# A change to a kernel

A Trainium2 kernel in raw Bass. Each change is traced through the code before it is run; then its result is given, and at the end why.

## The inputs

From the reference program:

~~~python
D_MODEL = 1024
BATCH = 1
SEQ = 256
DEPTH = 1
MEM_LEN = 256
GLA_HEADS = 4
GLA_DK = 64
GLA_DV = 128
GLA_RANK = 16
GLA_TAU = 16.0
GLA_CHUNK = 64
GLA_QK = GLA_HEADS * GLA_DK
GLA_V = GLA_HEADS * GLA_DV
FOX_HEADS = 4
FOX_HD = 128
FOX_W = FOX_HEADS * FOX_HD
FOX_BLOCK = 128
MEM_HEADS = 4
MEM_HD = 128
MEM_W = MEM_HEADS * MEM_HD
N_BRANCH = 3
BRANCH_W = 512
D_FF = -(-8 * D_MODEL // (3 * 256)) * 256
EPS = 1e-6
IN_SIZES = (GLA_QK, GLA_QK, GLA_V, GLA_V, GLA_RANK,
            FOX_W, FOX_W, FOX_W, FOX_HEADS,
            MEM_W,
            N_BRANCH * D_MODEL)
IN_WIDTH = sum(IN_SIZES)
IN_OFFSETS = tuple(int(o) for o in np.cumsum(IN_SIZES)[:-1])
DEPTH_2 = 2
N_MIXERS = 2
NORM_EPS = 1e-6
NEG = -1e30
D_FF_2 = 4 * D_MODEL
RET_HEADS = 4
RET_DK = D_MODEL // RET_HEADS
RET_DV = 2 * RET_DK
RET_CHUNK = 128
RET_THETA = 10000.0
RET_IN = 2 * RET_HEADS * RET_DK + 2 * RET_HEADS * RET_DV
MOBA_HEADS = 8
MOBA_DH = D_MODEL // MOBA_HEADS
MOBA_BLOCK = 256
def setup_inputs(seed=0):
    out = dict(first_inputs(seed))
    for name, value in second_inputs(seed + 1).items():
        if name != "x":
            out[name + "_2"] = value
    return out
def setup_inputs(seed=0):
    import zlib
    import numpy as np
    out = dict(_drawn_inputs(seed))
    spreads = {}
    factors = {'g_gla_out': 35.448,
     'b_fox_f': 26.056,
     'g_fox_q': 104.588,
     'g_fox_k': 107.333,
     'g_mem': 8.0,
     'g_mem_q': 8.0,
     'g_mem_k': 8.0,
     'ln_mlp_post_1_2': 21.488,
     'b_gla_a': 3.072,
     'g_ffn': 8.0,
     'ln_mix_post_0_2': 42.184,
     'ln_mlp_pre_0_2': 37.408,
     'ln_mlp_post_0_2': 40.816,
     'ln_mix_pre_1_2': 3.489,
     'ln_mix_post_1_2': 44.016,
     'ln_mix_pre_0_2': 4.31,
     'ln_mlp_pre_1_2': 8.0}
    for name, (base, spread) in spreads.items():
        noise = np.random.default_rng([zlib.crc32(name.encode()), seed]).standard_normal(out[name].shape)
        drawn = base * np.exp(spread * noise) if base else spread * noise
        out[name] = __import__('jax').numpy.asarray(drawn.astype(out[name].dtype))
    for name, factor in factors.items():
        out[name] = (out[name] * factor).astype(out[name].dtype)
    return out
~~~

## The kernel

This version passes the check below. Parts that the changes do not touch are left out, as marked.

~~~python
from contextlib import ExitStack
import numpy as np
import concourse.bass as bass
from concourse import mybir
F32 = mybir.dt.float32
F32R = mybir.dt.float32r
U32 = mybir.dt.uint32
EXP_AND_LN = 6
ALU = mybir.AluOpType
ACT = mybir.ActivationFunctionType
AX = mybir.AxisListType
P = 128
TOK = 256
D = 1024
DK = D // P
C = 512
EPS = 1e-6
# ... lines 18 to 22 left out
HD = 128
RING = 4
# ... lines 25 to 28 left out
def plan():
    G, U, kts = {}, {}, []
    def unit(name, widths):
        U[name] = len(U)
        G[name] = len(kts)
        kts.extend(widths)
# ... lines 35 to 64 left out
G, U, KTS = plan()
NG = len(KTS)
UNITS = list(U)
GEND = {n: (G[UNITS[k + 1]] if k + 1 < len(UNITS) else NG) for k, n in enumerate(UNITS)}
def plan_drain():
    drain, count = {}, {"act": 0, "dve": 0}
    for n in UNITS:
        by = "dve" if n.startswith(("gate", "branch", "wout", "ffd", "reto", "down", "mobao")) else "act"
# ... lines 73 to 76 left out
TOGETHER = [("branch_gla1", "branch_fox1"), ("wout0", "wout1"), ("mobao0", "mobao1")]
def reads(name, t):
    for a, b in TOGETHER:
# ... lines 80 to 85 stand in the diff
BRANCH_ROW = {"gla": 0, "fox": 1, "mem": 2}
def plan_aux():
    plan, used = {}, [0] * 4
    def use(name, banks, first=0):
        for b, bank in enumerate(banks):
# ... lines 91 to 145 left out
    use("x5T", [0, 1, 2, 3])
    for n in range(8):
# ... lines 148 to 153 stand in the diff
    i = np.arange(P)[None, :]
    same = (s // 64) == (i // 64)
# ... lines 156 to 173 left out
def rotary_tables():
# ... lines 175 to 184 left out
    tiles = lambda a: a.reshape(2, P, -1).transpose(1, 0, 2)
# ... lines 186 to 218 left out
def build(nc, wstream, x_in, mem_in, cpack, gpack, wsmall, w_a2, b_a, b_fox, b_gate, post, rett, mobat, dmask, out):
    ctx = ExitStack()
    with ctx:
# ... lines 222 to 229 left out
        xTh = at("xTh", [P, DK, TOK], 104, F32R)
        xTl = at("xTl", [P, DK, TOK], 112, F32R)
# ... lines 232 to 242 left out
        MQ = at("MQ", [P, 2, C], R + 28)
        GQK = at("GQK", [P, 2, C], R + 32)
        FQ = at("FQ", [P, 2, C], R + 24)
        FK = at("FK", [P, 2, C], R + 28)
# ... lines 247 to 250 left out
        GV = at("GV", [P, 2, C], R + 44)
# ... lines 252 to 260 left out
        mqT = at("mqT", [P, 4, TOK], R + 52)
# ... lines 262 to 271 left out
        go = at("go", [P, 2, C], R + 72)
# ... lines 273 to 286 left out
        RG = at("RG", [P, 4, 2, C], R + 48)
# ... lines 288 to 291 left out
        rge = at("rge", [P, 2, C], 127)
# ... lines 293 to 299 left out
        BQ = at("BQ", [P, 2, 2, C], R)
        BK = at("BK", [P, 2, 2, C], R + 8)
# ... lines 302 to 304 left out
        bqT = at("bqT", [P, 8, TOK], R + 24)
        bkT = at("bkT", [P, 8, TOK], R + 32)
# ... lines 307 to 313 left out
        def K(name, a=0, b=None):
            o, w = CONST[name]
            return cst[:, o + a:o + (w if b is None else b)]
# ... lines 317 to 319 left out
        def S(name, a=0, b=None):
            o, w = SCAL[name]
            return sc[:, o + a:o + (w if b is None else b)]
        ident = K("ident")
        sems = {}
        def sem(name):
            if name not in sems:
                sems[name] = ctx.enter_context(nc.semaphore(name))
            return sems[name]
# ... lines 329 to 332 left out
        half_done = sem("half_done")
# ... lines 334 to 340 left out
        def wait_unit(eng, name, t):
            if t == 0:
                eng.wait_ge(half_done, U[name] + 1)
            else:
                eng.wait_ge(gran_used, GEND[name])
        def wait_drained(eng, name, t):
            eng.wait_ge(drained[DRAIN[name][0]], reads(name, t))
        def ss_count(p, n, t):
            return 2 * t + n + 1 if p == "p4" else 2 * n + t + 1
        def bank(name, t):
            return ps[2 * (U[name] % 2) + t][:, :]
        def wait_aux(eng, name, b=0):
            k, n = AUX[(name, b)]
            eng.wait_ge(aux_ready[k], n)
            return aux[k]
# ... lines 356 to 358 left out
        def free(ins, name, b=0):
            return ins.then_inc(aux_free[AUX[(name, b)][0]], 1)
# ... lines 361 to 383 left out
                    sp.dma_start(out_rows[:, t, n * C:(n + 1) * C], x[:, t, n * C:(n + 1) * C]).then_inc(sem("out_done"), 16)
            sp.wait_ge(sem("out_done"), 64)
# ... lines 386 to 404 stand in the diff
            pool.dma_start(wsm[:, :, :], wsmall).then_inc(sem("small_in"), 16)
            pool.dma_start(wa2[:, :], w_a2).then_inc(sem("small_in"), 16)
            pool.dma_start(brow[:, :], b_a).then_inc(sem("small_in"), 16)
            pool.dma_start(S("b_fox"), b_fox.broadcast_to([P, 4])).then_inc(sem("small_in"), 16)
            pool.wait_ge(sem("cst_in"), 16)
# ... lines 410 to 416 stand in the diff
            for e in range(3):
                nc.gpsimd.tensor_tensor(gla_e[:, 1 + e, :, :], gla_e[:, 1 + e, :, :],
                                        GQK[:, :, 0:256] if e == 0 else GQK[:, :, 256:512],
                                        ALU.mult).then_inc(sem("gla_in"), 1)
            pool.wait_ge(sem("gg_rec"), 1)
            wait_drained(pool, "gg", 1)
# ... lines 423 to 438 stand in the diff
                    if k >= 2:
                        wait_drained(pool, GATES[k - 2], 1)
                    c0 = BRANCH_ROW[b] * D + n * C
                    pool.dma_start(grow[:, (k % 2) * C:(k % 2 + 1) * C], b_gate[:, c0:c0 + C].broadcast_to([P, C]))\
                        .then_inc(sem(f"bias{k % 2}"), 16)
            power("x1", 2)
            def swiglu(n, count):
                pool.wait_ge(sem("lsig_ready"), count + 2)
                gup = gu[:, n % 2, :, 0:256]
                nc.gpsimd.tensor_tensor(gup, gup, gu[:, n % 2, :, 256:512], ALU.mult).then_inc(sem("ff_prod"), 1)
                pool.wait_ge(sem("ff_prod"), count + 1)
                pool.wait_ge(sem("ff_rec"), count + 1)
                nc.gpsimd.tensor_tensor(gup, gup, fe[:, n % 2, :, :], ALU.mult).then_inc(sem("ff_h"), 1)
# ... lines 452 to 459 left out
            for h in range(4):
                wait_drained(pool, f"ret{8 + h}", 1)
                pool.wait_ge(sem("rg_rec"), h + 1)
                nc.gpsimd.tensor_tensor(RG[:, h, :, :], RG[:, h, :, :], rge[:, :, :], ALU.mult).then_inc(sem("rg_silu"), 1)
# ... lines 464 to 466 left out
            pool.dma_start(grow[:, :], post[0:1, :].broadcast_to([P, D])).then_inc(sem("post_in"), 16)
            def after_mix(p, xk, nxt):
                for t in range(2):
                    pool.wait_ge(sem(f"{p}_var"), t + 1)
                    nc.gpsimd.tensor_tensor(S(f"{p}_rstd", t, t + 1), S(f"{p}_var", t, t + 1),
                                            K("minus_half"), ALU.pow).then_inc(sem(f"{p}_rstd"), 1)
                if nxt is not None:
                    pool.wait_ge(drained["dve"], nxt[1])
                    pool.dma_start(grow[:, :], post[nxt[0]:nxt[0] + 1, :].broadcast_to([P, D])).then_inc(sem("post_in"), 16)
                    power(xk, 2)
            def squares(m):
                def one(n, count):
                    pool.wait_ge(drained["act"], 2 * count + (DRAIN[f"up{m}_0"][1] + 2))
                    h = hrow[:, n % 2, :, :]
                    nc.gpsimd.tensor_tensor(h, h, h, ALU.mult).then_inc(sem(f"h{m}_rows"), 1)
# ... lines 482 to 492 left out
            def rope(k, unit, rows, key):
# ... lines 494 to 497 left out
                for m, (half, f) in enumerate(((0, cos), (1, sin), (1, cos), (0, sin))):
                    nc.gpsimd.tensor_tensor(btmp[:, m, :, :, :], halves[half], f, ALU.mult).then_inc(sem("rope_part"), 1)
                pool.wait_ge(sem("rope_part"), 4 * k + 4)
                nc.gpsimd.tensor_tensor(halves[0], btmp[:, 0, :, :, :], btmp[:, 1, :, :, :], ALU.subtract).then_inc(sem("rope_half"), 1)
                nc.gpsimd.tensor_tensor(halves[1], btmp[:, 2, :, :, :], btmp[:, 3, :, :, :], ALU.add).then_inc(sem(key), 1)
                pool.wait_ge(sem("rope_half"), k + 1)
                pool.wait_ge(sem(key), k // 2 + 1)
# ... lines 505 to 511 left out
        def _(pe):
# ... lines 513 to 521 left out
            def granule(slot, lo_value, th, tl, kts, pair, first, last, read_out):
                pe.wait_ge(lo_ready, lo_value)
                for t in range(2):
                    if first:
                        read_out(t)
                    mm = half_granule(slot, th, tl, kts, pair, t, first, last)
# ... lines 528 to 537 stand in the diff
                return range(k0, k0 + KTS[g])
            def product(name, operand, before=None, leave=0):
                th, tl = operand
                for g in range(G[name], GEND[name] - leave):
                    if before and g - G[name] in before:
                        before[g - G[name]]()
                    granule(g % RING, g + 1, th, tl, kts_of(name, g), U[name] % 2, g == G[name], g == GEND[name] - 1,
                            bank_read(name))
            def tile_by_tile(steps, before, steps0=None, ready=None):
# ... lines 547 to 576 left out
            def turn_rows(name, rows, b):
                turn(name, b, [(kk * TOK + t * P, rows[:, t, (2 * b + kk) * P:(2 * b + kk + 1) * P])
                               for kk in range(2) for t in range(2)])
# ... lines 580 to 603 left out
            product("mk", (memTh, memTl), before={0: lambda: wait_operand("memT", (0, 1)), 1: turn_x})
# ... lines 605 to 637 left out
            for name, mat in (("cum", "chunk_upto"), ("suf", "chunk_after")):
                o = open_aux(name)
                for t in range(2):
                    mm = nc.tensor.matmul(o[:, t * 256:(t + 1) * 256], K(mat), gla_e[:, 0, t, :], start=True, stop=True)
                done(mm, name)
            o = open_aux("dec")
            for pr in range(2):
                for t in range(2):
# ... lines 646 to 655 stand in the diff
            product("gg", (xTh, xTl))
            wait_read(pe, "gqT")
# ... lines 658 to 668 left out
            wait_drained(pe, "gv", 1)
# ... lines 670 to 705 left out
            def turn_probs(name, h, pr, key, causal=False):
                pe.wait_ge(sem(key), 2 * h + 2)
# ... lines 708 to 716 left out
            wait_operand("mqT", range(2))
# ... lines 718 to 804 left out
            with pe.Fori(1, 5) as i:
                for n in (1, 2):
                    ff_unit(n, i)
# ... lines 808 to 814 stand in the diff
                return go_on
            product("ffd0", (ffTh, ffTl), before={q: ff_ready(q) for q in range(6)})
            product("ffd1", (ffTh, ffTl), leave=RING)
            tile_by_tile(steps_of(["ffd1"], (ffTh, ffTl)), {(1, 1): next_tile("x2T", x, added("ffd1"), 0)})
            begin(["ret0", "ret1"], "x2T", x, added("ffd1"))
            product("ret2", (xTh, xTl))
            def turn_rot(name, rows, key, j):
                pe.wait_ge(sem(key), j + 1)
# ... lines 823 to 857 left out
            product("ret8", (xTh, xTl))
            ret_out(2)
            ret_out(3)
            product("ret9", (xTh, xTl))
            product("ret10", (xTh, xTl))
            def turn_ret(h):
                pe.wait_ge(sem("ry_rows"), 2 * h + 2)
# ... lines 865 to 872 stand in the diff
                    if 1 <= h < 3:
                        turn_ret(h + 1)
                    wait_operand(f"ryT{h}", range(2))
                return go_on
            product("reto0", (ryTh, ryTl), before={h: ret_half0(h) for h in range(4)})
            tile_by_tile(steps_of(["reto1"], (ryTh, ryTl)), {(1, 2): next_tile("x3T", x, rows_ready("x3"), 0)})
            def mlp(m, xname, after):
                begin([f"up{m}_0", f"up{m}_1"], f"{xname}T", x, rows_ready(xname))
# ... lines 881 to 906 left out
                def before(q):
# ... lines 908 to 918 left out
            product("moba2", (xTh, xTl))
            def turn_moba(name, rows, key, j):
                pe.wait_ge(sem(key), j + 1)
                for b in range(2):
                    turn_rows(f"{name}{j}", rows[:, j, :, :], b)
            turn_moba("bqT", BQ, "bq_rot", 0)
            turn_moba("bkT", BK, "bk_rot", 0)
            product("moba3", (xTh, xTl))
            wait_operand("bqT0", range(2))
# ... lines 928 to 937 stand in the diff
                wait_operand("bqT1", range(2))
                wait_operand("bkT1", range(2))
                for h in range(4):
                    scores("bsc", h, bqT, bkT, 4)
            product("moba5", (xTh, xTl), before={1: second_scores})
# ... lines 943 to 945 left out
            wait_drained(pe, "moba4", 1)
# ... lines 947 to 959 left out
        def _(act):
# ... lines 961 to 971 left out
            def split(g, i=None):
                if g >= NG:
                    return
                slot, nk = g % RING, KTS[g]
                land, used = 16 * (g // RING + 1), g + 1 - RING
                act.wait_ge(landed[slot], land if i is None else i * 16 + land)
                if g >= RING:
                    act.wait_ge(gran_used, used if i is None else i * RING + used)
                nc.scalar.activation(Wh[:, slot, 0:nk, :], raw[:, slot, 0:nk, :], ACT.Copy).then_inc(hi_ready, 1)
            def unit(name, read_out=None, *urgent):
                for g in range(G[name], GEND[name] - 1):
                    split(g + RING)
                if read_out:
                    read_out()
                for step in urgent:
                    step()
# ... lines 988 to 994 stand in the diff
                                             scale=S(f"{key}_rstd", t, t + 1)).then_inc(drained["act"], 1)
                return go
            def high(name, b, dst, kts, gain=None):
                o = wait_aux(act, name, b)
                if gain is None:
                    nc.scalar.activation(dst[:, kts[0]:kts[-1] + 1, :], o[:, 0:TOK * len(kts)], ACT.Copy)\
                        .then_inc(sem(f"{name}_hi"), 1)
                    return
                for j, kt in enumerate(kts):
                    nc.scalar.activation(dst[:, kt, :], o[:, j * TOK:(j + 1) * TOK], ACT.Copy,
                                         scale=gcol(gain, kt)).then_inc(sem(f"{name}_hi"), 1)
            def high_tile(name, t, dst, gain=None):
                for b in (2 * t, 2 * t + 1):
                    o = wait_aux(act, name, b)
                    k0 = 4 * (b - 2 * t)
                    if gain is None:
                        nc.scalar.activation(dst[:, k0:k0 + 4, t * P:(t + 1) * P], o[:, :].rearrange("p (k t) -> p k t", t=P),
                                             ACT.Copy).then_inc(sem(f"{name}_hi"), 1)
                        continue
                    for j in range(4):
                        nc.scalar.activation(dst[:, k0 + j, t * P:(t + 1) * P], o[:, j * P:(j + 1) * P], ACT.Copy,
                                             scale=gcol(gain, k0 + j)).then_inc(sem(f"{name}_hi"), 1)
# ... lines 1017 to 1028 left out
            def square(scratch, src, total, signal, count, scale=1.0):
                if squared:
                    act.wait_ge(*squared.pop())
                nc.scalar.activation(scratch, src, ACT.Square, scale=scale, accum_out=total).then_inc(signal, 1)
                squared.append((signal, count))
            def square_sums(key, rows_of, scratch):
                for t in range(2):
                    square(scratch, rows_of[:, t, :], S(f"{key}_ss", t, t + 1), sem(f"{key}_ss"), t + 1)
# ... lines 1037 to 1049 left out
            nc.scalar.activation(wsmh[:, :, :], wsm[:, :, :], ACT.Copy).then_inc(sem("wsm_hi"), 1)
# ... lines 1051 to 1067 left out
            link(nc.scalar.activation(gla_e[:, 2, :, :], gla_e[:, 1, :, :], ACT.Exp, scale=-1.0))
            nc.scalar.activation(gla_e[:, 3, :, :], gla_e[:, 2, :, :], ACT.Ln, bias=1.0).then_inc(sem("gla_l"), 1)
            unit("gqk", rows("gqk", lambda t: GQK[:, t, :], "x0"))
            tau = 1.0 / 16.0
            o = wait_aux(act, "cum")
            nc.scalar.activation(gla_e[:, 1, :, :], o[:, :], ACT.Exp, scale=tau)
            free(nc.scalar.activation(gla_e[:, 2, :, :], o[:, :], ACT.Exp, scale=-tau), "cum")
            o = wait_aux(act, "suf")
# ... lines 1076 to 1090 stand in the diff
                    nc.scalar.activation(GG[:, t, :], bank("gg", t), ACT.Copy,
                                         scale=S("x0_rstd", t, t + 1)).then_inc(drained["act"], 1)
                wait_drained(act, "gg", 1)
# ... lines 1094 to 1096 left out
            unit("fq", rows("fq", lambda t: FQ[:, t, :], "x0"))
# ... lines 1098 to 1124 left out
            def gate_log(b, n, tiles=(0, 1)):
                def go():
# ... lines 1127 to 1140 left out
            def fq_turned():
                act.wait_ge(sem("q_gains"), 2)
# ... lines 1143 to 1180 left out
            def ff(n, i=None):
# ... lines 1182 to 1186 left out
                for t in range(2):
                    if t == 0:
                        act.wait_ge(half_done, count + (U["ffn0"] + 1))
                    else:
                        act.wait_ge(gran_used, GEND[name] if i is None else i * RING + GEND[name])
                    o = bank(name, t)
                    nc.scalar.activation(fe[:, n % 2, t, :], o[:, 0:256], ACT.Abs,
                                         scale=S("x1_rstd", t, t + 1)).then_inc(sem("ff_abs"), 1)
                    nc.scalar.activation(gu[:, n % 2, t, :], o[:, :], ACT.Copy,
                                         scale=S("x1_rstd", t, t + 1)).then_inc(drained["act"], 1)
                act.wait_ge(sem("ff_abs"), count * 2 + 2)
                nc.scalar.activation(fe[:, n % 2, :, :], fe[:, n % 2, :, :], ACT.Exp, scale=-1.0).then_inc(sem("ff_exp"), 1)
                act.wait_ge(sem("ff_exp"), count + 1)
                nc.scalar.activation(fe[:, n % 2, :, :], fe[:, n % 2, :, :], ACT.Ln, bias=1.0).then_inc(sem("log_ready"), 1)
                split(GEND[name] - 1 + RING, i)
                act.wait_ge(sem("lsig_ready"), count + 2)
                nc.scalar.activation(fe[:, n % 2, :, :], fe[:, n % 2, :, :], ACT.Exp).then_inc(sem("ff_rec"), 1)
            def ff_high(n, i=None):
                k, use = AUX[(f"ffT{n}", 0)]
                act.wait_ge(aux_ready[k], use if i is None else i + use)
# ... lines 1207 to 1213 stand in the diff
            ff(2)
            ff_high(1)
            with act.Fori(1, 5) as i:
# ... lines 1217 to 1226 stand in the diff
            wait_drained(act, "ffd1", 1)
            square_sums("x2", x, junk2[:, :])
            for j in range(2):
                unit(f"ret{j}", rows(f"ret{j}", lambda t: RQ[:, t, j * C:(j + 1) * C], "x2"))
            unit("ret2", rows("ret2", lambda t: RK[:, t, 0:C], "x2"))
            def rq_turned(j):
                for b in range(2):
                    o = wait_aux(act, f"rqT{j}", b)
                    nc.scalar.activation(rqT[:, 4 * j + 2 * b:4 * j + 2 * b + 2, :], o[:, :], ACT.Copy)\
# ... lines 1236 to 1241 left out
            def gate_rows(h):
                def go():
                    act.wait_ge(sem("rk_rot"), 2)
                    if h:
                        act.wait_ge(sem("rg_silu"), h)
                    for t in range(2):
                        wait_unit(act, f"ret{8 + h}", t)
                        o = bank(f"ret{8 + h}", t)
                        nc.scalar.activation(rge[:, t, :], o[:, :], ACT.Abs, scale=S("x2_rstd", t, t + 1))
                        nc.scalar.activation(RG[:, h, t, :], o[:, :], ACT.Copy,
                                             scale=S("x2_rstd", t, t + 1)).then_inc(drained["act"], 1)
                    if h < 3:
                        gate_log_rows(h)
                return go
            def gate_log_rows(h):
                wait_drained(act, f"ret{8 + h}", 1)
                log_part(rge[:, :, :])
            def ret_rows(h):
                for t in range(2):
                    o = wait_aux(act, f"ro{h}", t)
# ... lines 1262 to 1268 stand in the diff
            ret_rows(1)
            unit("ret8", gate_rows(0))
            sigmoid(rge[:, :, :], 13, sem("rg_rec"))
            ret_rows(2)
            ret_rows(3)
            unit("ret9", gate_rows(1))
            sigmoid(rge[:, :, :], 14, sem("rg_rec"))
            unit("ret10", gate_rows(2))
            sigmoid(rge[:, :, :], 15, sem("rg_rec"))
            def ry_high(h):
                for b in range(2):
                    k, use = AUX[(f"ryT{h}", b)]
# ... lines 1281 to 1288 stand in the diff
                    ry_high(h + 1)
                if h < 3:
                    split(G["reto0"] + h + RING)
            def down_squares(p, name, n, tiles=(0, 1)):
                for t in tiles:
                    wait_unit(act, name, t)
                    square(junk[:, 0:C], bank(name, t), S(f"{p}_ss", 2 * t + n, 2 * t + n + 1), sem(f"{p}_ss"), ss_count(p, n, t),
                           scale=D ** -0.5)
            down_squares("p2", "reto0", 0)
            split(G["reto0"] + 3 + RING)
            cross(GEND["reto1"], "x3T", "mpre0", lambda t: down_squares("p2", "reto1", 1, (t,)))
            def mlp(m, xname, p, after, gain):
                act.wait_ge(sem(f"{xname}_rows"), 4)
                square_sums(xname, x, junk[:, :])
                def up(n, i=None):
# ... lines 1304 to 1306 left out
                    for t in range(2):
                        if t == 0:
                            act.wait_ge(half_done, count + (U[f"up{m}_0"] + 1))
                        else:
                            act.wait_ge(gran_used, GEND[name] if i is None else i * RING + GEND[name])
                        nc.scalar.activation(hrow[:, n % 2, t, :], bank(name, t), ACT.Relu,
                                             scale=S(f"{xname}_rstd", t, t + 1)).then_inc(drained["act"], 1)
                    split(GEND[name] - 1 + RING, i)
                def h_high(n, i=None):
                    dst = hTh[:, :, :].rearrange("p (n b k) t -> p n b k t", b=2, k=2)
                    for b in range(2):
                        k, use = AUX[(f"h{m}T{n % 2}", b)]
                        use += (n - n % 2) // 2
# ... lines 1320 to 1326 stand in the diff
                with act.Fori(1, 4) as i:
                    up(0, i)
# ... lines 1329 to 1333 left out
                for g in range(G[f"down{m}_0"] + 1, GEND[f"down{m}_0"] - 1):
# ... lines 1335 to 1349 left out
            def bq_turned(j):
                for b in range(2):
                    o = wait_aux(act, f"bqT{j}", b)
                    free(nc.scalar.activation(bqT[:, 4 * j + 2 * b:4 * j + 2 * b + 2, :], o[:, :], ACT.Copy,
                                              scale=float(HD) ** -0.5), f"bqT{j}", b)
# ... lines 1355 to 1393 left out
        def _(dve):
# ... lines 1395 to 1399 left out
            def split(g, i=None):
                if g >= NG:
                    return
                slot, nk = g % RING, KTS[g]
                dve.wait_ge(hi_ready, g + 1 if i is None else i * RING + (g + 1))
                nc.vector.tensor_tensor(Wl[:, slot, 0:nk, :], raw[:, slot, 0:nk, :], Wh[:, slot, 0:nk, :].bitcast(F32),
                                        ALU.subtract).then_inc(lo_ready, 1)
            def unit(name, read_out=None, *urgent):
                for g in range(G[name], GEND[name] - 1):
                    split(g + RING)
                if read_out:
                    read_out()
                for step in urgent:
                    step()
                split(GEND[name] - 1 + RING)
# ... lines 1415 to 1446 left out
            def cross(g, name, gain, rows):
                rows(0)
                split(g)
                low_tile(name, 0, xTl, xTh, gain)
# ... lines 1451 to 1454 left out
                low_tile(name, 1, xTl, xTh, gain)
            def per_kt(o, n):
                return o[:, 0:n * TOK].rearrange("p (k t) -> p k t", t=TOK)
# ... lines 1458 to 1469 stand in the diff
                    .then_inc(sem("lsig_ready"), 1)
            def x_stats(k):
                power_in(k, 2, D, 2)
            def turned(name, b, dst, scale=None):
                o = wait_aux(dve, name, b)
                if scale is None:
                    free(nc.vector.tensor_copy(dst, o[:, :]), name, b)
                else:
                    free(nc.vector.tensor_scalar(dst, o[:, :], scale, None, ALU.mult), name, b)
# ... lines 1479 to 1487 left out
            power_in("mem", 2, D, 2)
# ... lines 1489 to 1491 left out
            nc.vector.tensor_scalar(S("gmq_s"), gcol("g_mq"), float(HD) ** -0.5, None, ALU.mult).then_inc(sem("q_gains"), 1)
            nc.vector.tensor_scalar(S("gfq_s"), gcol("g_fq"), float(HD) ** -0.5, None, ALU.mult).then_inc(sem("q_gains"), 1)
            x_stats("x0")
            unit("mk")
            head_sums("mk")
# ... lines 1497 to 1503 stand in the diff
                for t in range(2):
                    i = nc.vector.scalar_tensor_tensor(out=S("ffz", 4 * t, 4 * t + 4), in0=o[:, 32 * t + 16:32 * t + 20],
                                                       scalar=S("x0_rstd", t, t + 1), in1=S("b_fox"), op0=ALU.mult, op1=ALU.add)
                    if t == 1:
                        free(i, "small")
# ... lines 1509 to 1512 left out
                nc.vector.tensor_scalar(S("nlf"), S("lf"), -1.0, None, ALU.mult).then_inc(sem("nlf"), 1)
# ... lines 1514 to 1560 left out
            def normed(k, h, pr, rec, total, widths):
                link(nc.vector.reciprocal(rec(0, 2), total(0, 2)))
                for t in range(2):
                    v = pr[:, h % 4, t, 0:widths[t]]
                    nc.vector.tensor_scalar(v, v, rec(t, t + 1), None, ALU.mult).then_inc(sem(f"{k}_prob"), 1)
# ... lines 1566 to 1570 left out
            def gate_rows(b, n):
                def go():
                    k = 3 * n + BRANCHES.index(b)
                    dve.wait_ge(sem(f"bias{k % 2}"), 16 * (k // 2 + 1))
                    for t in range(2):
                        wait_unit(dve, f"gate_{b}{n}", t)
                        nc.vector.scalar_tensor_tensor(out=gate[b][:, t, :], in0=bank(f"gate_{b}{n}", t),
                                                       scalar=S("x0_rstd", t, t + 1), in1=grow[:, (k % 2) * C:(k % 2 + 1) * C],
                                                       op0=ALU.mult, op1=ALU.add).then_inc(sem("gate_z"), 1)
                    for t in (0, 1) if (b, n) != ("mem", 0) else (0,):
                        gate_lsig(b, n, t)
                return go
# ... lines 1583 to 1587 left out
            def branch_rows(b, n):
                def go(tiles=(0, 1)):
                    dve.wait_ge(sem("gate_rec"), 3 * n + BRANCHES.index(b) + 1)
                    for t in tiles:
# ... lines 1592 to 1596 left out
                        if b != "mem":
# ... lines 1598 to 1600 left out
                            nc.vector.tensor_tensor(m, m, gate[b][:, t, :], ALU.add).then_inc(sem("merged"), 1)
# ... lines 1602 to 1658 left out
            def add_rows(name, n):
                def go(tiles=(0, 1)):
                    for t in tiles:
                        wait_unit(dve, name, t)
                        v = x[:, t, n * C:(n + 1) * C]
                        nc.vector.tensor_tensor(v, bank(name, t), v, ALU.add).then_inc(drained["dve"], 1)
# ... lines 1665 to 1675 left out
            def ff_low(n, i=None):
                k, use = AUX[(f"ffT{n}", 0)]
                count = n if i is None else i * 2 + n
                dve.wait_ge(sem("ffT_hi"), count + 1)
                lo = ffTl[:, :, :].rearrange("p (n k) t -> p n k t", k=2)
                hi = f32(ffTh).rearrange("p (n k) t -> p n k t", k=2)
                nc.vector.tensor_tensor(lo[:, count, :, :], per_kt(aux[k], 2), hi[:, count, :, :], ALU.subtract)\
                    .then_inc(aux_free[k], 1)
            ff(0)
            ff(1)
            ff_low(0)
            ff(2)
            ff_low(1)
            with dve.Fori(1, 5) as i:
# ... lines 1690 to 1699 stand in the diff
                split(g + RING)
            cross(GEND["ffd1"], "x2T", "pre0", lambda t: add_rows("ffd1", 1)((t,)))
            x_stats("x2")
            dve.wait_ge(sem("rtab_in"), 16)
            def rotate(rows, j, key):
                def go():
                    wait_drained(dve, f"ret{j + (2 if key == 'rk_rot' else 0)}", 1)
# ... lines 1707 to 1715 left out
                    nc.vector.tensor_tensor(xs, xs, ts, ALU.add).then_inc(sem(key), 1)
                    dve.wait_ge(sem(key), j + 1)
# ... lines 1718 to 1735 left out
            def ry_rows(h):
                dve.wait_ge(sem("rg_silu"), h + 1)
                for t in range(2):
                    nc.vector.scalar_tensor_tensor(out=RO[:, t, h, :], in0=RO[:, t, h, :],
                                                   scalar=S("ro_rstd", 2 * h + t, 2 * h + t + 1), in1=RG[:, h, t, :],
                                                   op0=ALU.mult, op1=ALU.mult).then_inc(sem("ry_rows"), 1)
            def ry_low(h):
                for b in range(2):
                    k, _ = AUX[(f"ryT{h}", b)]
                    dve.wait_ge(sem("ryT_hi"), 2 * h + b + 1)
                    kt = 4 * h + 2 * b
                    nc.vector.tensor_tensor(ryTl[:, kt:kt + 2, :], per_kt(aux[k], 2), f32(ryTh)[:, kt:kt + 2, :],
                                            ALU.subtract).then_inc(aux_free[k], 1)
            unit("ret8", lambda: log_sigmoid(rge[:, :, :], RG[:, 0, :, :], 13))
# ... lines 1750 to 1764 stand in the diff
                    ry_low(h + 2)
                split(G["reto0"] + h + RING)
            def gained(p, name, n, k):
# ... lines 1768 to 1774 stand in the diff
            def ygs(p):
                return ygr if p in ("p2", "p4") else yg
            def residual(p, name, xname, tiles=(0, 1)):
                for t in tiles:
                    dve.wait_ge(sem(f"{p}_ss"), ss_count(p, 1, t))
                    nc.vector.scalar_tensor_tensor(out=S(f"{p}_var", t, t + 1), in0=S(f"{p}_ss", 2 * t, 2 * t + 1), scalar=EPS,
                                                   in1=S(f"{p}_ss", 2 * t + 1, 2 * t + 2), op0=ALU.add,
                                                   op1=ALU.add).then_inc(sem(f"{p}_var"), 1)
                for t in tiles:
                    wait_drained(dve, name, t)
                    dve.wait_ge(sem(f"{p}_rstd"), t + 1)
                    for n in range(2):
                        v = x[:, t, n * C:(n + 1) * C]
                        nc.vector.scalar_tensor_tensor(out=v, in0=ygs(p)[:, t, n * C:(n + 1) * C], scalar=S(f"{p}_rstd", t, t + 1),
                                                       in1=v, op0=ALU.mult, op1=ALU.add).then_inc(sem(f"{xname}_rows"), 1)
            gained("p2", "reto0", 0, 1)()
            split(G["reto0"] + 3 + RING)
            def normed_rows(p, name, k, after):
                def go(t):
                    gained(p, name, 1, k)((t,))
                    residual(p, name, after, (t,))
                return go
            cross(GEND["reto1"], "x3T", "mpre0", normed_rows("p2", "reto1", 1, "x3"))
            def mlp(m, xname, p, after, gain, post_k):
                x_stats(xname)
                def up(n, i=None):
                    name = f"up{m}_{n}"
                    split(G[name] + RING, i)
                    split(GEND[name] - 1 + RING, i)
# ... lines 1804 to 1839 left out
            def bk_turned(j):
                for b in range(2):
                    turned(f"bkT{j}", b, bkT[:, 4 * j + 2 * b:4 * j + 2 * b + 2, :])
            def masked_max(h):
# ... lines 1844 to 1852 left out
                nc.vector.tensor_scalar(b, nm, NEG, None, ALU.add).then_inc(sem("b_max"), 1)
            def moba_probs(h):
# ... lines 1855 to 1857 left out
                link(nc.vector.scalar_tensor_tensor(out=S("bs_l", *ks), in0=S("bs_b", *ks), scalar=float(TOK), in1=S("bs_sum", *ks),
                                                    op0=ALU.mult, op1=ALU.add))
                link(nc.vector.reciprocal(S("bs_rec", *ks), S("bs_l", *ks)))
                for t in range(2):
                    v = pr[:, h % 4, t, :]
                    nc.vector.tensor_scalar(v, v, S("bs_b", 2 * h + t, 2 * h + t + 1), S("bs_rec", 2 * h + t, 2 * h + t + 1),
                                            ALU.add, ALU.mult).then_inc(sem("b_prob"), 1)
            bk_turned(0)
            unit("moba3")
            for h in range(4):
# ... lines 1868 to 1877 stand in the diff
                for h in range(4, 8):
                    masked_max(h)
# ... lines 1880 to 1896 left out
    I = {k: np.asarray(v) for k, v in inputs.items()}
# ... lines 1898 to 1946 left out
~~~

## The check

Each version is built for the chip and then run in the instruction-level simulator with its race detector on. The run must end, and the outputs must be finite and agree with the reference within bounds. A version can fail by a data race, a semaphore race, a deadlock, NaN or inf, wrong values, a read of memory that it has not written, or a refusal by the build. The simulator fills memory that was never written with NaN and refuses most reads of bytes that still belong to an earlier tile. The race detector takes semaphore waits and drains, with what follows from them, as order. Queue order serves between TensorE's matmuls and transposes, except in the row-tile case below; on another engine it does not order a compute instruction's write after an earlier compute instruction's read, whatever the distance. It also counts as data races, when nothing orders them, two engines on one PSUM bank and 32-partition quadrant, reads included; two matmuls from different row tiles of one tiling mode into one bank and quadrant; and two Pool instructions in which different Q7 cores both read or both write the same 16 partitions, the cores being counted from each operand's start partition. A wait on an engine's compute instruction covers its earlier compute instructions. Most reads of SBUF or PSUM bytes last written under another tensor's name are refused, padding included.

## Change 1, to the kernel above

~~~diff
--- before.py
+++ after.py
@@ -80,6 +80,7 @@
         if name in (a, b):
             return DRAIN[a][1] + 2 * t + (name == b) + 1
     return DRAIN[name][1] + t + 1
+POST_NORM = {"reto": "p2", "down0_": "p3", "mobao": "p4", "down1_": "p5"}
 MOBA_COLS = [0, 1024, 512, 1536, 2048, 2560]
 IN_COLS = {"gqk": 0, "gv": 512, "gg": 1024, "fq": 1552, "fk": 2064, "fv": 2576, "mq": 3092}
 GATE_COL = {"gla": 3604, "fox": 3604 + D, "mem": 3604 + 2 * D}
@@ -148,6 +149,8 @@
         use(f"h1T{n}", [2 * n % 4, 2 * n % 4 + 1])
     return plan
 AUX = plan_aux()
+NORMS = {key: n + 1 for n, key in enumerate(
+    ("mem", "x0", "mk", "mq", "go", "fq", "fk", "x1", "x2", "ro", "x3", "x4", "x5"))}
 CONST = {}
 def pack_constants():
     s = np.arange(P)[:, None]
@@ -386,19 +389,19 @@
         @block.gpsimd
         def _(pool):
             def power(key, n):
-                pool.wait_ge(sem(f"{key}_var"), 1)
+                pool.wait_ge(sem("norm_var"), NORMS[key])
                 nc.gpsimd.tensor_tensor(S(f"{key}_rstd", 0, n), S(f"{key}_var", 0, n),
-                                        K("minus_half").broadcast_to([P, n]), ALU.pow).then_inc(sem(f"{key}_rstd"), 1)
+                                        K("minus_half").broadcast_to([P, n]), ALU.pow).then_inc(sem("norm_rstd"), 1)
             def per_head(rows):
                 return rows[:, :, :].rearrange("p t (h d) -> p (t h) d", d=HD)
             def times_head(rows, key):
-                pool.wait_ge(sem(f"{key}_rstd"), 1)
+                pool.wait_ge(sem("norm_rstd"), NORMS[key])
                 v = per_head(rows)
                 return nc.gpsimd.tensor_tensor(v, v, S(f"{key}_rstd").unsqueeze(2).broadcast_to([P, 8, HD]), ALU.mult)
             def head_norm(key, unit, rows, before):
                 wait_drained(pool, unit, 1)
                 if before:
-                    pool.wait_ge(sem(before), 1)
+                    pool.wait_ge(sem("norm_var"), NORMS[before])
                 nc.gpsimd.tensor_tensor(sq[:, :, :], rows[:, :, :], rows[:, :, :], ALU.mult).then_inc(sem(f"{key}_sq"), 1)
                 power(key, 8)
                 times_head(rows, key).then_inc(sem(f"{key}_unit"), 1)
@@ -410,7 +413,7 @@
             power("mem", 2)
             power("x0", 2)
             head_norm("mk", "mk", MK, None)
-            head_norm("mq", "mq", MQ, "mk_var")
+            head_norm("mq", "mq", MQ, "mk")
             wait_drained(pool, "gqk", 1)
             wait_read(pool, "cum")
             wait_read(pool, "suf")
@@ -423,16 +426,16 @@
             nc.gpsimd.tensor_tensor(GG[:, :, :], GG[:, :, :], gexp[:, :, :], ALU.mult).then_inc(sem("gg_silu"), 1)
             for t in range(2):
                 wait_read(pool, "o", t)
-            pool.wait_ge(sem("mq_var"), 1)
+            pool.wait_ge(sem("norm_var"), NORMS["mq"])
             nc.gpsimd.tensor_tensor(sq[:, :, :], go[:, :, :], go[:, :, :], ALU.mult).then_inc(sem("go_sq"), 1)
             power("go", 8)
             pool.wait_ge(sem("gg_silu"), 1)
             nc.gpsimd.tensor_tensor(GG[:, :, :], go[:, :, :], GG[:, :, :], ALU.mult).then_inc(sem("go_gated"), 1)
             pool.wait_ge(sem("go_gated"), 1)
             times_head(GG, "go").then_inc(sem("go_unit"), 1)
-            head_norm("fq", "fq", FQ, "go_var")
-            head_norm("fk", "fk", FK, "fq_var")
-            pool.wait_ge(sem("fk_var"), 1)
+            head_norm("fq", "fq", FQ, "go")
+            head_norm("fk", "fk", FK, "fq")
+            pool.wait_ge(sem("norm_var"), NORMS["fk"])
             for n in range(2):
                 for q, b in enumerate(BRANCHES):
                     k = 3 * n + q
@@ -528,10 +531,15 @@
                     if t == 0 and last:
                         mm.then_inc(half_done, 1)
                 mm.then_inc(gran_used, 1)
+            def wait_squares(name, t):
+                for unit, p in POST_NORM.items():
+                    if name[:-1] == unit:
+                        pe.wait_ge(sem(f"{p}_ss"), ss_count(p, int(name[-1]), t))
             def bank_read(name):
                 def wait(t):
                     if U[name] >= 2:
                         wait_drained(pe, UNITS[U[name] - 2], t)
+                        wait_squares(UNITS[U[name] - 2], t)
                 return wait
             def kts_of(name, g):
                 k0 = sum(KTS[G[name]:g])
@@ -646,10 +654,11 @@
                     mm = nc.tensor.matmul(o[:, 4 * pr + 2 * t:4 * pr + 2 * t + 2], gla_e[:, 0, t, pr * P:(pr + 1) * P],
                                           K("half"), start=True, stop=True)
             done(mm, "dec")
-            pe.wait_ge(sem("mq_unit"), 1)
-            for b in range(2):
-                turn_rows("mqT", MQ, b)
-            product("gv", (xTh, xTl))
+            def turn_mq():
+                pe.wait_ge(sem("mq_unit"), 1)
+                for b in range(2):
+                    turn_rows("mqT", MQ, b)
+            product("gv", (xTh, xTl), before={1: turn_mq})
             for name, e in (("gqT", 1), ("gkT", 2)):
                 pe.wait_ge(sem("gla_in"), e)
                 turn_rows(name, gla_e[:, e, :, :], 0)
@@ -808,7 +817,7 @@
                     ff_turned(n - 1, i)
             def ff_ready(q):
                 def go_on():
-                    if q == 1:
+                    if q == 3:
                         ff_turned(10)
                     for n in range(2 * q, min(2 * q + 2, FFN // 256)):
                         wait_operand(f"ffT{n}", (0,))
@@ -865,8 +874,7 @@
                 for b in range(2):
                     turn(f"ryT{h}", b, [(kk * TOK + t * P, RO[:, t, h, (2 * b + kk) * P:(2 * b + kk + 1) * P])
                                         for kk in range(2) for t in range(2)])
-            turn_ret(0)
-            product("ret11", (xTh, xTl))
+            product("ret11", (xTh, xTl), before={1: lambda: turn_ret(0)})
             turn_ret(1)
             def ret_half0(h):
                 def go_on():
@@ -928,10 +936,8 @@
             wait_operand("bkT0", range(2))
             for h in range(4):
                 scores("bsc", h, bqT, bkT)
-            def turn_second():
-                turn_moba("bqT", BQ, "bq_rot", 1)
-                turn_moba("bkT", BK, "bk_rot", 1)
-            product("moba4", (xTh, xTl), before={1: turn_second})
+            product("moba4", (xTh, xTl), before={1: lambda: turn_moba("bqT", BQ, "bq_rot", 1)})
+            turn_moba("bkT", BK, "bk_rot", 1)
             for h in range(4):
                 turn_probs("bpT", h, bprob, "b_prob")
             def second_scores():
@@ -988,7 +994,7 @@
                 split(GEND[name] - 1 + RING)
             def rows(name, dst, key):
                 def go():
-                    act.wait_ge(sem(f"{key}_rstd"), 1)
+                    act.wait_ge(sem("norm_rstd"), NORMS[key])
                     for t in range(2):
                         wait_unit(act, name, t)
                         nc.scalar.activation(dst(t), bank(name, t), ACT.Copy,
@@ -1076,15 +1082,16 @@
             free(nc.scalar.activation(gla_e[:, 3, :, :], o[:, :], ACT.Exp, scale=tau), "suf")
             o = wait_aux(act, "dec")
             free(nc.scalar.activation(S("dec"), o[:, 0:8], ACT.Exp, scale=tau), "dec")
-            act.wait_ge(sem("q_gains"), 1)
-            for b in range(2):
-                o = wait_aux(act, "mqT", b)
-                free(nc.scalar.activation(mqT[:, 2 * b:2 * b + 2, :], o[:, :], ACT.Copy, scale=S("gmq_s")), "mqT", b)
-            unit("gv", rows("gv", lambda t: GV[:, t, :], "x0"))
+            def mq_turned():
+                act.wait_ge(sem("q_gains"), 1)
+                for b in range(2):
+                    o = wait_aux(act, "mqT", b)
+                    free(nc.scalar.activation(mqT[:, 2 * b:2 * b + 2, :], o[:, :], ACT.Copy, scale=S("gmq_s")), "mqT", b)
+            unit("gv", mq_turned, rows("gv", lambda t: GV[:, t, :], "x0"))
             o = wait_aux(act, "gqT")
             free(nc.scalar.activation(gqT[:, :, :], o[:, :], ACT.Copy, scale=64.0 ** -0.5), "gqT")
             def gg_rows():
-                act.wait_ge(sem("x0_rstd"), 1)
+                act.wait_ge(sem("norm_rstd"), NORMS["x0"])
                 for t in range(2):
                     wait_unit(act, "gg", t)
                     nc.scalar.activation(gexp[:, t, :], bank("gg", t), ACT.Abs, scale=S("x0_rstd", t, t + 1))
@@ -1207,7 +1214,7 @@
                 dst = ffTh[:, :, :].rearrange("p (n k) t -> p n k t", k=2)
                 nc.scalar.activation(dst[:, n if i is None else i * 2 + n, :, :], aux[k][:, :], ACT.Copy)\
                     .then_inc(sem("ffT_hi"), 1)
-            act.wait_ge(sem("x1_rstd"), 1)
+            act.wait_ge(sem("norm_rstd"), NORMS["x1"])
             ff(0)
             ff(1)
             ff_high(0)
@@ -1217,10 +1224,10 @@
                 for n in (1, 2):
                     ff(n, i)
                     ff_high(n - 1, i)
-            split(G["ffd0"] + RING)
-            ff_high(10)
-            for g in range(G["ffd0"] + 1, GEND["ffd0"]):
+            for g in range(G["ffd0"], GEND["ffd0"]):
                 split(g + RING)
+                if g == G["ffd0"] + 2:
+                    ff_high(10)
             for g in range(G["ffd1"], GEND["ffd1"] - RING):
                 split(g + RING)
             cross(GEND["ffd1"], "x2T", "pre0")
@@ -1262,7 +1269,7 @@
                     nc.scalar.activation(RO[:, t, h, :], o[:, :], ACT.Copy)
                     k, n = AUX[(f"ro{h}", t)]
                     square(junk[:, 0:C], o[:, :], S("ro_ss", 2 * h + t, 2 * h + t + 1), aux_free[k], n)
-            act.wait_ge(sem("x2_rstd"), 1)
+            act.wait_ge(sem("norm_rstd"), NORMS["x2"])
             for h in range(4):
                 wait_read(act, "rsc", h)
             ret_rows(0)
@@ -1281,8 +1288,7 @@
                     act.wait_ge(aux_ready[k], use)
                     nc.scalar.activation(ryTh[:, 4 * h + 2 * b:4 * h + 2 * b + 2, :], aux[k][:, :], ACT.Copy)\
                         .then_inc(sem("ryT_hi"), 1)
-            ry_high(0)
-            unit("ret11", gate_rows(3), lambda: ry_high(1), lambda: gate_log_rows(3))
+            unit("ret11", lambda: ry_high(0), gate_rows(3), lambda: ry_high(1), lambda: gate_log_rows(3))
             sigmoid(rge[:, :, :], 16, sem("rg_rec"))
             for h in range(4):
                 if 1 <= h < 3:
@@ -1320,7 +1326,7 @@
                         act.wait_ge(aux_ready[k], use if i is None else i + use)
                         nc.scalar.activation(dst[:, n if i is None else i * 2 + n, b, :, :], aux[k][:, :], ACT.Copy)\
                             .then_inc(sem(f"h{m}T_hi"), 1)
-                act.wait_ge(sem(f"{xname}_rstd"), 1)
+                act.wait_ge(sem("norm_rstd"), NORMS[xname])
                 up(0)
                 up(1)
                 h_high(0)
@@ -1458,12 +1464,12 @@
             def power_in(key, n, width, need):
                 dve.wait_ge(sem(f"{key}_ss"), need)
                 nc.vector.tensor_scalar(S(f"{key}_var", 0, n), S(f"{key}_ss", 0, n), 1.0 / width, EPS, ALU.mult, ALU.add)\
-                    .then_inc(sem(f"{key}_var"), 1)
+                    .then_inc(sem("norm_var"), 1)
             def head_sums(key):
                 dve.wait_ge(sem(f"{key}_sq"), 1)
                 link(nc.vector.tensor_reduce(S(f"{key}_ss"), sq[:, :, :].rearrange("p t (h d) -> p (t h) d", d=HD), AX.X, ALU.add))
                 nc.vector.tensor_scalar(S(f"{key}_var"), S(f"{key}_ss"), 1.0 / HD, EPS, ALU.mult, ALU.add)\
-                    .then_inc(sem(f"{key}_var"), 1)
+                    .then_inc(sem("norm_var"), 1)
             def log_sigmoid(rows, z, count):
                 dve.wait_ge(sem("log_ready"), count)
                 nc.vector.scalar_tensor_tensor(out=rows, in0=z, scalar=0.0, in1=rows, op0=ALU.min, op1=ALU.subtract)\
@@ -1497,7 +1503,7 @@
             def narrow():
                 o = wait_aux(dve, "small")
                 dve.wait_ge(sem("small_in"), 64)
-                dve.wait_ge(sem("x0_rstd"), 1)
+                dve.wait_ge(sem("norm_rstd"), NORMS["x0"])
                 for t in range(2):
                     nc.vector.tensor_scalar(S("ga", 16 * t, 16 * t + 16), o[:, 32 * t:32 * t + 16], S("x0_rstd", t, t + 1), None,
                                             ALU.mult).then_inc(sem("ga_rows"), 1)
@@ -1690,10 +1696,10 @@
                 for n in (1, 2):
                     ff(n, i)
                     ff_low(n - 1, i)
-            split(G["ffd0"] + RING)
-            ff_low(10)
-            for g in range(G["ffd0"] + 1, GEND["ffd0"] - 1):
+            for g in range(G["ffd0"], GEND["ffd0"] - 1):
                 split(g + RING)
+                if g == G["ffd0"] + 2:
+                    ff_low(10)
             add_rows("ffd0", 0)()
             split(GEND["ffd0"] - 1 + RING)
             for g in range(G["ffd1"], GEND["ffd1"] - RING):
@@ -1750,15 +1756,14 @@
             for h in range(4):
                 for t in range(2):
                     wait_read(dve, f"ro{h}", t)
-            nc.vector.tensor_scalar(S("ro_var"), S("ro_ss"), 1.0 / C, EPS, ALU.mult, ALU.add).then_inc(sem("ro_var"), 1)
+            nc.vector.tensor_scalar(S("ro_var"), S("ro_ss"), 1.0 / C, EPS, ALU.mult, ALU.add).then_inc(sem("norm_var"), 1)
             unit("ret9", lambda: log_sigmoid(rge[:, :, :], RG[:, 1, :, :], 14))
-            dve.wait_ge(sem("ro_rstd"), 1)
+            dve.wait_ge(sem("norm_rstd"), NORMS["ro"])
             ry_rows(0)
             unit("ret10", lambda: log_sigmoid(rge[:, :, :], RG[:, 2, :, :], 15))
             ry_rows(1)
-            ry_low(0)
             ry_rows(2)
-            unit("ret11", lambda: ry_low(1), lambda: log_sigmoid(rge[:, :, :], RG[:, 3, :, :], 16))
+            unit("ret11", lambda: ry_low(0), lambda: ry_low(1), lambda: log_sigmoid(rge[:, :, :], RG[:, 3, :, :], 16))
             ry_rows(3)
             for h in range(3):
                 if h < 2:
@@ -1768,7 +1773,7 @@
                 def go(tiles=(0, 1)):
                     dve.wait_ge(sem("post_in"), 16 * k)
                     for t in tiles:
-                        dve.wait_ge(sem(f"{p}_ss"), ss_count(p, n, t))
+                        wait_unit(dve, name, t)
                         nc.vector.tensor_tensor(ygs(p)[:, t, n * C:(n + 1) * C], bank(name, t), grow[:, n * C:(n + 1) * C],
                                                 ALU.mult).then_inc(drained["dve"], 1)
                 return go
@@ -1868,10 +1873,10 @@
                 masked_max(h)
             moba_probs(0)
             moba_probs(1)
-            bk_turned(1)
             moba_probs(2)
             moba_probs(3)
             unit("moba4")
+            bk_turned(1)
             for h in (1, 3):
                 turned("bpT", h, bpT[:, h, :, :])
             def second_max():
~~~

### Trace

1. Hunks in order.
- `POST_NORM` maps unit stems to p2..p5; `NORMS` numbers 13 norms, mem=1 to x5=13.
- Pool: `power`, `times_head`, `head_norm` and the go/fk waits move from per-key semaphores to `norm_var` and `norm_rstd`.
- PE: `wait_squares` joins `bank_read`.
- PE: the mqT turn moves inside gv, ffT10's turn from q=1 to q=3, ryT0's turn inside ret11, and bkT1's turn after moba4.
- ACT: rstd waits renamed; mqT, ffT10 and ryT0 copies moved to match.
- DVE: var increments and rstd waits renamed; `ff_low(10)`, `ry_low(0)` and `bk_turned(1)` moved.
- DVE: `gained` swaps `wait_ge(sem(f"{p}_ss"), ss_count(p, n, t))` for `wait_unit(dve, name, t)`, touching PSUM banks of reto, down and mobao.

2. Norm counters. The printed DVE order is mem, x0 (`x_stats("x0")`), mk, then later x2 and ro, then x3 in `mlp`. These agree with NORMS 1, 2, 3, then 9, 10, 11. Every printed `norm_var` increment is on DVE and every `norm_rstd` increment is on Pool. Could a wait be met by the wrong increment? `power("mk", 8)` waits for 3, and only DVE's third increment makes it 3. `rows("ret0", ..., "x2")` waits for 9. DVE and Pool are strict FIFO, so the counts rise in the listed order. `after_mix` keeps its own `{p}_rstd`, separate from these. The left-out middle norms cannot be counted in full, but the go, fq, fk sequence on Pool matches 5, 6, 7. No fault shows.

3. mqT. gv granule 0 runs, then `turn_mq` waits for `mq_unit`, which Pool raises through `head_norm("mq", ...)` before it touches gla_e. Can ACT hold it up? ACT first runs `split(g + RING)` for g up to GEND-2. Those need `gran_used` up to GEND-1, which needs granule 0, and that comes before `turn_mq`. `turn_mq` needs its aux banks free: the foxcum free comes on DVE before its gqk unit, and the cum free comes earlier on ACT. ACT then reaches `mq_turned`. No cycle. The order dec, mqT, gqT on PE is kept.

4. ffT10. D_FF is 2816, giving 22 k-tiles and 11 pairs; ffd0 has before-hooks 0..5. At q=3 PE turns pair 10 and then waits for pairs 6 and 7. ACT's split for g=G+2 needs `gran_used` = G+3, granule 2's completion, which precedes the hook. `ff_high(10)` follows, then the split for G+3. PE granule 3 uses weights split four granules earlier. Hook q=5 is the first needing pair 10. DVE does `ff_low(10)` after the same split. This closes.

5. ryT0. Hook 1 of ret11 waits for `ry_rows` = 2, produced by `ry_rows(0)` before DVE enters ret10's unit. ACT copies it after its first ret11 split and DVE subtracts after its own. Then comes `turn_ret(1)`; `ry_low(0)` waits for `ryT_hi`, issued by `ry_high(0)` before `gate_rows(3)`. No cycle.

6. bkT1. PE turns it after moba4's product. DVE reaches `bk_turned(1)` after all of `unit("moba4")`, including the last split, which needs ACT's `hi_ready`. The last split depends on moba4's completed granules, not on bkT1. ACT's order here is left out; on the printed lines nothing closes a loop.

7. PE bank reuse. Was `drained["dve"]` formerly a proxy for ACT's squares? Yes, since `gained` waited for ss first. Now `wait_squares` adds it: for "reto0", `name[:-1]` is "reto", so p2 and `ss_count("p2", 0, t)` = t+1. For "down0_1" the stem is "down0_". So the write after ACT's read is covered in `bank_read`. The reuse inside `tile_by_tile` and `begin` is left out.

8. `gained` itself. ACT's `down_squares` does `wait_unit(act, name, t)`, then `square(junk[:, 0:C], bank(name, t), ...)`, raising `{p}_ss`. For p2, n=0, t=0, DVE now does: `post_in` ≥ 16, `half_done` ≥ U["reto0"]+1, then `tensor_tensor(ygr..., bank(name, t), grow..., ALU.mult)`. Both engines read `ps[2 * (U[name] % 2)]`, all 128 partitions and 512 fp32 columns: the same full bank in the same four quadrants. Does anything else order them?

9. The neighbours before that read: DVE's last action is `split(G["reto0"] + 2 + RING)`, waiting for `hi_ready` from ACT's split of that granule. ACT issues that split before `down_squares("p2", "reto0", 0)`, so it gives no order after the square. ACT's next split, G+3+RING, comes after the squares, but DVE's matching split stands after `gained(...)()`. `post_in` comes from Pool's grow load. The residual's wait for `{p}_ss` is later and only at n=1. In the other direction, ACT's square waits for `half_done` and, through `squared`, its own previous square; never `drained["dve"]`. So the two reads are unordered both ways.

10. Is read against read harmless? No. The Trainium skill's PSUM page states that two engines on one bank and quadrant at once raise `PSUM_COLLISION`, ScalarE read with VectorE read included, and the colliding readers mostly get wrong data. The stated check counts it as a data race. It repeats for t=1, where both wait for `gran_used` ≥ GEND["reto0"], and for reto1: there ACT's `down_squares` and DVE's `gained` in `cross` both use `wait_unit`, and neither waits for the other's read. In practice both are released by the same matmul completion, so the overlap is likely as well as unordered.

11. Weighing: the renamed semaphores and the moved turns close on the printed lines, and no earlier stage shows a deadlock or an unwritten read. The removed ss wait leaves ACT and DVE reading one PSUM bank with no ordering, first at reto0, on every schedule as far as ordering goes. The forecast is a PSUM bank conflict reported as a data race.

Verdict before the run: it fails with a data race (chance of passing: 4 in 100).

### Result

The version failed with a data race.

~~~text
PsumBankConflict: PSUM bank conflict (core 0): Activation READ(ps0) and the earlier DVE READ(ps0) both use PSUM bank 0, partitions 0-31, and nothing orders them: the earlier instruction is DVE instruction #385 and engine Activation is only synchronized with DVE instructions through #382.
Prior Instruction I-7885 : DVE TensorTensor wait:S[half_done]>=49 out=[dt.float32@ygr_126_set:[[2048, 128], [1, 512]]] in=[dt.float32@ps0_set:[[512, 128], [1, 512]], dt.float32@grow_58_set:[[1024, 128], [1, 512]]] op=AluOpType.mult  update:S[drained_dve]++1
Current Instruction I-6546 : ACT Activation wait:S[aux_free3]>=21 out=[dt.float32@junk_123_set:[[1024, 128], [1, 512]], dt.float32@sc_57_set+198:[[446, 128], [1, 1]]] in=[dt.float32@ps0_set:[[512, 128], [1, 512]], 0, 0.03125, 0] func=ActivationFunctionType.Square  update:S[p2_ss]++1
~~~

## Trying a fix

Steps 8 and 9 found it: `gained` waits half_done>=49, while `down_squares` waits aux_free3>=21; both read ps0. Activation is synchronized through DVE #382, not #385. Restoring the `{p}_ss` wait in the shared `gained` orders every printed p and tile; `wait_squares` can stay.

~~~diff
--- before.py
+++ after.py
@@ -1774,5 +1774,5 @@
                     dve.wait_ge(sem("post_in"), 16 * k)
                     for t in tiles:
-                        wait_unit(dve, name, t)
+                        dve.wait_ge(sem(f"{p}_ss"), ss_count(p, n, t))
                         nc.vector.tensor_tensor(ygs(p)[:, t, n * C:(n + 1) * C], bank(name, t), grow[:, n * C:(n + 1) * C],
                                                 ALU.mult).then_inc(drained["dve"], 1)
~~~

DVE now reads each bank only after ACT's square of that tile has completed, and that square already waited for the matmul. ACT never waits for this DVE read before squaring, so no loop closes. The PE's extra waits name squares that `gained` also needs. The remaining risk is a fault the first one hid in the later moba moves or the x3 to x5 norm counts, whose neighbours are partly left out; that risk looks small. Chance of passing: 90 in 100.

The patched version passed the check.

The run confirms that restoring the `{p}_ss` wait in the shared `gained` removes the conflict; the patched version was not run on a chip. It cures the fault by ordering two reads that must not overlap, and gives up only the multiply's freedom to start before the square ends. The renamed norm semaphores and moved turns stay. `wait_squares` also stays, though `drained["dve"]` again implies what it waits for, and no run tested it alone.

## Why change 1 failed

The deciding rule is in the stated check, which counts two engines on one PSUM bank and quadrant as a race, reads included. Before the change, the `{p}_ss` wait in `gained` put DVE's read after ACT's completed square.

A chip would be harmed when the reads overlap: the Trainium skill's PSUM page reports `PSUM_COLLISION` for a ScalarE read with a VectorE read, and mostly wrong data for the readers. The failing version on a chip: not run.

The trace in hindsight. The forecast was right. Steps 8 and 9 decided it, and the message confirms the bank, the unit and the engines. Step 2 holds on the printed lines: its counts 3, 9, 10 and 11 agree with `NORMS`, but the middle of the count rested on left-out lines. Steps 6 and 7 also leaned on left-out ACT and `tile_by_tile` code. The patched version keeps the renamed norm semaphores and the moved turns of steps 2 to 6 and passed, so the simulator objects to none of them there.

To carry over. When a wait on another engine's read of a PSUM bank is replaced by a wait on the matmul that filled it, check that something else still orders the two reads wherever they share a quadrant of that bank. A new wait on PE protects the next write and what follows from it, not two concurrent readers before it.
